# A change to a kernel

A Trainium2 kernel in Tile for eight cores. Each change is traced through the code before it is run; then its result is given, and at the end why.

## The inputs

From the reference program:

~~~python
D_MODEL = 2048
BATCH = 1
SEQ = 256
DEPTH = 2
GRID_W = 64
CTX_LEN = 256
GLA_HEADS = 4
GLA_DK = 256
GLA_DV = 256
GLA_KEY_W = GLA_HEADS * GLA_DK
GLA_VAL_W = GLA_HEADS * GLA_DV
GLA_GATE_RANK = 16
GLA_TAU = 16.0
GLA_CHUNK = 64
CONV_W = D_MODEL // 2
CONV_K = 3
POOL_W = D_MODEL
POOL_WINDOWS = (2, 4, 8, 16)
POOL_GROUP = POOL_W // len(POOL_WINDOWS)
E_SIZES = (GLA_KEY_W, GLA_VAL_W, GLA_GATE_RANK, GLA_GATE_RANK, GLA_KEY_W, GLA_VAL_W,
           CONV_W, CONV_W, CONV_W, CONV_W)
E_IN = sum(E_SIZES)
E_STATE_COLS = GLA_KEY_W + GLA_VAL_W + 2 * GLA_GATE_RANK
E_MIX = GLA_VAL_W + CONV_W
O_IN = 2 * POOL_W
LN_EPS = 1e-5
kernel_name = 'hybrid_gla_shortconv_pool_deepnorm_prefix'
_drawn_inputs = setup_float32
def setup_float32(seed: int = 0) -> dict:
    key = jax.random.key(0)
    ks = jax.random.split(key, 20)
    ne = (DEPTH + 1) // 2
    no = DEPTH // 2
    beta = (8.0 * DEPTH) ** -0.25
    def nrm(k, shape, s):
        return jax.random.normal(k, shape, jnp.float32) * s
    return {
        'x': nrm(ks[0], (BATCH, SEQ, D_MODEL), 1.0),
        'c': nrm(ks[1], (BATCH, D_MODEL), 1.0),
        'ctx': nrm(ks[2], (BATCH, CTX_LEN, D_MODEL), 1.0),
        'c_ctx': nrm(ks[3], (D_MODEL,), 1.0),
        'w_ada': nrm(ks[4], (DEPTH, D_MODEL, 3 * D_MODEL), 0.5 * D_MODEL ** -0.5),
        'b_ada': nrm(ks[5], (DEPTH, 3 * D_MODEL), 0.02),
        'ln_g': 1.0 + nrm(ks[6], (DEPTH, D_MODEL), 0.02),
        'ln_b': nrm(ks[7], (DEPTH, D_MODEL), 0.02),
        'w_in_e': nrm(ks[8], (ne, D_MODEL, E_IN), D_MODEL ** -0.5),
        'w_gate_f': nrm(ks[9], (ne, GLA_GATE_RANK, GLA_KEY_W), GLA_GATE_RANK ** -0.5),
        'b_gate_f': nrm(ks[10], (ne, GLA_KEY_W), 0.1),
        'w_gate_b': nrm(ks[11], (ne, GLA_GATE_RANK, GLA_KEY_W), GLA_GATE_RANK ** -0.5),
        'b_gate_b': nrm(ks[12], (ne, GLA_KEY_W), 0.1),
        'gla_norm_w': 1.0 + nrm(ks[13], (ne, GLA_DV), 0.02),
        'conv_w': nrm(ks[14], (ne, CONV_K, CONV_W), CONV_K ** -0.5),
        'w_out_e': nrm(ks[15], (ne, E_MIX, D_MODEL), beta * E_MIX ** -0.5),
        'w_in_o': nrm(ks[16], (no, D_MODEL, O_IN), D_MODEL ** -0.5),
        'w_pool': nrm(ks[17], (no, len(POOL_WINDOWS), POOL_GROUP, POOL_GROUP), POOL_GROUP ** -0.5),
        'pool_scale': 1.0 + nrm(ks[18], (no, POOL_W), 0.02),
        'w_out_o': nrm(ks[19], (no, POOL_W, D_MODEL), beta * POOL_W ** -0.5),
    }
def setup_float32(seed=0):
    import zlib
    import numpy as np
    out = dict(_drawn_inputs(seed))
    spreads = {}
    factors = {'ctx': 6.51,
     'c_ctx': 8.0,
     'b_ada': 6.833,
     'w_gate_f': 8.0,
     'b_gate_f': 8.0,
     'w_gate_b': 8.0,
     'b_gate_b': 8.0,
     'gla_norm_w': 48.163,
     'pool_scale': 49.293}
    for name, (base, spread) in spreads.items():
        noise = np.random.default_rng([zlib.crc32(name.encode()), seed]).standard_normal(out[name].shape)
        drawn = base * np.exp(spread * noise) if base else spread * noise
        out[name] = jnp.asarray(drawn.astype(out[name].dtype))
    for name, factor in factors.items():
        out[name] = (out[name] * factor).astype(out[name].dtype)
    return out
def setup_inputs():
    return {k: jnp.asarray(v).astype(jnp.bfloat16) for k, v in setup_float32(0).items()}
~~~

## The kernel

This version passes the check below. Parts that the changes do not touch are left out, as marked.

~~~python
import numpy as np
import ml_dtypes
from concourse import mybir
import concourse.bass as bass
from concourse.libnrt import PhysicalAddress, get_dma_mask_from_physical, logical_to_physical_core_id
BF = mybir.dt.bfloat16
F32 = mybir.dt.float32
ACT = mybir.ActivationFunctionType
ALU = mybir.AluOpType
AX = mybir.AxisListType
D = 2048
L = 256
KT = 16
EPS = 1e-5
ALPHA = 4.0 ** 0.25
SMALL = (1, 2, 4, 8, 16)
BIG = (32, 64, 128)
WINDOWS = (2, 4, 8, 16)
def input_shard_spec():
    every = ("core_a", "core_b", "hbm")
    return {
        "x": (None, None, every),
# ... lines 23 to 61 left out
def phys_of(arm, rank):
    base = arm.logical - arm.logical % 8
    return logical_to_physical_core_id(base + rank, arm.node_id_4)
# ... lines 65 to 68 left out
def arrivals(arm, rank):
    return bin(get_dma_mask_from_physical(phys_of(arm, rank), arm.pa.phys)).count("1")
def kernel(tc, ins, outs):
# ... lines 72 to 77 left out
    mg_d = nc.inline_tensor(mg_np, name="pool_mix_table")
    inv_d = nc.inline_tensor(inv_np, name="pool_count_table")
    PE, DVE, POOL, SP, SC = (mybir.EngineType.PE, mybir.EngineType.DVE, mybir.EngineType.Pool, mybir.EngineType.SP,
                             mybir.EngineType.Activation)
    sp = nc.sync.partition_id()
    with tc.sbuf_pool(name="sbuf", bufs=1) as pool, tc.psum_pool(name="psum", bufs=1) as ps, tc.manual_schedule():
        def sb(shape, dt, name, **kw):
            return pool.tile(shape, dt, name=name, **kw)
        def bank(name, i):
            return ps.tile([128, 512], F32, name=name, tag=f"bank{i}")
        def bankb(name, i):
            return ps.tile([128, 1024], BF, name=name, tag=f"bank{i}")
        mm = nc.tensor.matmul
        def warm(n):
            if n:
                w = bank("warm", 7)
                for _ in range(n):
                    mm(w[:], lhsT=wrm[:, 0:128], rhs=wrm[:], start=True, stop=True)
        tt_ = nc.vector.tensor_tensor
# ... lines 97 to 100 left out
        AB = sb([128, 2, 4, 256], BF, "AB")
        QG = sb([128, 2, 256], BF, "QG")
        CD = sb([128, 2, 2, 256], BF, "CD")
        ya_all = sb([128, 8, 256], BF, "ya_all")
        yb_all = sb([128, 8, 256], BF, "yb_all")
        o_recv = sb([128, 512], BF, "o_recv")
        mod1 = sb([128, 8, 4], F32, "mod1")
        t_all = [sb([128, 8, 256], BF, f"t_all{j}") for j in range(2)]
# ... lines 109 to 116 left out
        UX, UX1, UC, SAX, SAC, SB, SCD, SYA, SO, SYB, SM1, ST0, ST1, SST1, SZ, SZ0, SZ1, SSA, SSB, SGA, SGB = range(21)
        with tc.collective(replica_groups=group, shared_outs=shared, sems=21) as cc:
            S = cc.sems
            incs = {}
            def bcast(i, dst, src, pat):
                incs[i] = (cc.remote_dma_broadcast_einops(dst, src, remote_sem=S[i], repeat=pat), dst)
            def arrive(i):
                cc.wait_inc(S[i], incs[i][0], acquire=[incs[i][1]])
            def swap(sends, waits):
                for arm in tc.SwitchCoreId([POOL], n=128):
                    r = arm.logical % 8
                    for i, dst, src in sends:
                        cc.remote_dma(dst(r % 2), src(r % 2), remote_sem=S[i], **send_args(arm, r ^ 1))
                    for i, dst, *n in waits:
                        cc.wait_inc(S[i], arrivals(arm, r ^ 1) * (n[0] if n else 1), acquire=[dst(r % 2)])
            DEP = mybir.DependencyInfo(mybir.DependencyClass.Sync, mybir.DependencyReason.DATA)
            big = []
            def ld(out, in_, after=None, eng=None):
                i = (eng or nc.sync).dma_start(out=out, in_=in_)
                if after is not None:
                    for a in (after if isinstance(after, (list, tuple)) else [after]):
                        tc.add_manual_dep(i.ins, a.ins.name, DEP, reason="pace")
                return i
            def ldw(out, in_, after=None):
                deps = [big[-2]] if len(big) >= 2 else []
                if after is not None:
                    deps.append(after)
                big.append(ld(out, in_, after=deps))
# ... lines 145 to 147 left out
            ident = sb([128, 128], BF, "ident")
# ... lines 149 to 152 left out
            wB = sb([128, KT, 256], BF, "wB", tag="w8b")
            def halves(dst, src, after=None):
                v = src.rearrange("(k p) n -> p k n", p=128)
                for hh in range(2):
                    ldw(dst[:, 8 * hh:8 * hh + 8, :], v[:, 8 * hh:8 * hh + 8, :], after=after)
                    after = None
# ... lines 159 to 170 left out
            wv0 = [ins["w_ada"][0, :, bass.ds(a * D + sp * 256, 256)].rearrange("(k p) n -> p k n", p=128) for a in range(2)]
            def ld_ada(a, hh):
                big.append(ld(wada0[:, a, 8 * hh:8 * hh + 8, :], wv0[a][:, 8 * hh:8 * hh + 8, :]))
            wie = ins["w_in_e"][0]
# ... lines 175 to 201 left out
            ones_f = sb([128, 256], F32, "ones_f")
# ... lines 203 to 210 left out
            ident_f = sb([128, 128], F32, "ident_f")
# ... lines 212 to 242 left out
            cols = sb([128, 40], F32, "cols")
# ... lines 244 to 248 left out
            wBv = wie[:, bass.ds(2080 + par * 1024 + hd * 256, 256)].rearrange("(k p) n -> p k n", p=128)
            for hh in range(2):
                big.append(ld(wB[:, 8 * hh:8 * hh + 8, :], wBv[:, 8 * hh:8 * hh + 8, :], after=xev))
            bcast(UC, uTc[:], uo[1][:], "R p j f -> S p R j f")
            masks = sb([128, 11, 64], BF, "masks")
            ld(masks[:], mask_d[:], after=uev)
            wCD = sb([128, 2, KT, 256], BF, "wCD", tag="w16a")
            halves(wCD[:, 0], wie[:, bass.ds(5152 - par * 1024 + hd * 256, 256)])
            halves(wCD[:, 1], wie[:, bass.ds(6176 + par * 1024 + hd * 256, 256)])
            nla = [sb([128, 2, 256], F32, f"nla{v}") for v in range(2)]
            rT = [sb([64, 256], BF, f"rT{v}") for v in range(2)]
            gx = sb([128, 514], F32, "gx")
# ... lines 261 to 265 left out
            pend = []
            def fill(n):
                for _ in range(min(n, len(pend))):
                    f = pend.pop(0)
                    f()
            def ux(v, k):
                return uTx[k % 2][:, k // 2, :] if v == 0 else uTc[:, k // 2, k % 2, :]
            KORD = list(range(0, KT, 2)) + list(range(1, KT, 2))
# ... lines 274 to 280 left out
            def evac_r(v, aps):
                for t in range(2):
                    nc.vector.tensor_copy(out=rtk[v][:, t, 0:32], in_=aps[t][:, 256:288])
                    tt_(out=rtk[v][:, t, 32:64], in0=aps[t][:, 256:288], in1=rtk[v][:, t, 0:32], op=ALU.subtract)
            def evac_ab(v, aps):
                for t in range(2):
                    nc.scalar.copy(AB[:, bass.ds(acp, 1), 2 * v + t, :], aps[t][:, 0:256].unsqueeze(1))
            def gate_r(v):
                rp = bankb("rp", 1)
                for t in range(2):
                    nc.tensor.transpose(rp[0:64, 128 * t:128 * t + 128], rtk[v][:, t, :], ident[:])
                nc.scalar.copy(rT[v][:], rp[0:64, 0:256])
            def gate_zmm(v):
                zp = bank("zp", (2, 1)[v])
                for d in range(2):
                    mm(zp[:, 256 * d:256 * d + 256], lhsT=wg_bf[:, d, :], rhs=rT[v][:], start=True, stop=True)
                return zp
# ... lines 298 to 306 left out
            dfs = {}
            def level_diff(s, eng=None):
                sub = (eng or nc.vector).tensor_tensor
                nb = 128 // s
                df = sb([128, 2, 256], F32, f"df{s}", tag="df", bufs=8)
                opv = gop.rearrange("p (d b h s) -> p d b h s", d=2, b=nb, h=2)
                dfv = df[:].rearrange("p d (b h s) -> p d b h s", b=nb, h=2)
                ref = gref[:, :, s:257:2 * s].unsqueeze(3).to_broadcast([128, 2, nb, s])
                sub(out=dfv[:, :, :, 0, :], in0=ref, in1=opv[:, :, :, 0, :], op=ALU.subtract)
                sub(out=dfv[:, :, :, 1, :], in0=opv[:, :, :, 1, :], in1=ref, op=ALU.subtract)
                dfs[s] = df
# ... lines 318 to 320 left out
            tots = sb([128, 2], F32, "tots")
            def level_exp(s):
                des[s] = sb([128, 2, 256], BF, f"de{s}", tag="de", bufs=8)
                nc.scalar.activation(des[s][:], dfs[s][:], ACT.Exp, scale=-1.0 / 16)
            def projT(w, name, i):
                o = bank(name, i)
                for m in range(2):
                    for k in range(KT):
                        pend.append(lambda m=m, k=k: mm(o[:, 256 * m:256 * m + 256], lhsT=w[:, k, 128 * m:128 * m + 128], rhs=ux(0, k), start=k == 0, stop=k == KT - 1))
                return o
            kqk = sb([128, 3, 256], BF, "kqk")
            kcx = sb([128, 256], BF, "kcx")
            W = {}
            def level_mul(s, eng=None):
                mul = (eng or nc.vector).tensor_tensor
                nb = 128 // s
                w = sb([128, 2, 256], BF, f"wl{s}", tag="wl", bufs=8)
                wvw = w[:].rearrange("p d (b h s) -> p d b h s", b=nb, h=2)
                dev = des[s][:].rearrange("p d (b h s) -> p d b h s", b=nb, h=2)
                kv = kqk[:].rearrange("p d (b h s) -> p d b h s", b=nb, h=2)
                for h in range(2):
                    mul(out=wvw[:, :, :, h, :], in0=dev[:, :, :, h, :], in1=kv[:, h:h + 2, :, h, :], op=ALU.mult)
                W[s] = w
            cmb = sb([128, 11, 64], BF, "cmb")
            lev_ps = {}
            def score_mm(s):
                w = W[s]
                if s == 128:
                    mm(ab[:, 0, 128:256], lhsT=w[:, 0, 0:128], rhs=w[:, 0, 128:256], start=True, stop=True)
                    mm(ab[:, 1, 0:128], lhsT=w[:, 1, 128:256], rhs=w[:, 1, 0:128], start=True, stop=True)
                elif s == 64:
                    for t in range(2):
                        o = 128 * t
                        mm(ab[0:64, t, o + 64:o + 128], lhsT=w[:, 0, o:o + 64], rhs=w[:, 0, o + 64:o + 128], start=True, stop=True)
                        mm(ab[64:128, t, o:o + 64], lhsT=w[:, 1, o + 64:o + 128], rhs=w[:, 1, o:o + 64], start=True, stop=True)
                elif s == 32:
                    for t in range(2):
                        for h in range(2):
                            o, p0 = 128 * t + 64 * h, 64 * h
                            mm(ab[p0:p0 + 64, t, o:o + 64], lhsT=w[:, 0, o:o + 64], rhs=w[:, 0, o:o + 64], start=True, stop=True)
                    for t in range(2):
                        for h in range(2):
                            o, p0 = 128 * t + 64 * h, 64 * h
                            mm(ab[p0 + 32:p0 + 64, t, o:o + 32], lhsT=w[:, 1, o + 32:o + 64], rhs=w[:, 1, o:o + 32], start=True, stop=True)
                else:
                    n = SMALL[::-1].index(s)
                    c = bank("cps", 2 + n % 2)[:, 0:192].rearrange("p (a c) -> p a c", a=3)
                    lev_ps[s] = c
                    for t in range(2):
                        for b in range(4):
                            o = 128 * t + 32 * b
                            for d in range(2):
                                mm(c[32 * b:32 * b + 32, d, 32 * t:32 * t + 32], lhsT=w[:, d, o:o + 32], rhs=w[:, d, o:o + 32], start=True, stop=True)
                            if s == 16:
                                mm(c[32 * b:32 * b + 32, 2, 32 * t:32 * t + 32], lhsT=kqk[:, 0, o:o + 32], rhs=kqk[:, 1, o:o + 32], start=True, stop=True)
            def score_mask(s):
                n = SMALL[::-1].index(s)
                lo, hi = (0, 3) if n == 0 else (2 * n + 1, 2 * n + 3)
                tt_(out=cmb[:, lo:hi, :], in0=lev_ps[s][:, 0:hi - lo, :], in1=masks[:, lo:hi, :], op=ALU.mult)
            def score_sum(s):
                n = SMALL[::-1].index(s)
                lo, hi = (0, 3) if n == 0 else (2 * n + 1, 2 * n + 3)
                for i in range(lo, hi):
                    mm(red[:, 0:64], lhsT=ident[:], rhs=cmb[:, i, :], start=i == 0, stop=i == 10, skip_group_check=True)
# ... lines 385 to 397 left out
            nc.scalar.activation(pre[:], mhalf[:, 0:1], ACT.Exp)
            level_diff(128, nc.gpsimd)
            level_diff(32)
            level_diff(16)
            fill(64)
            bsend = sb([128, 256], BF, "bsend")
            nc.scalar.copy(bsend[:], bp[:, bass.ds((1 - acp) * 256, 256)])
            bev = nc.scalar.copy(QG[:, bass.ds(acp, 1), :], bp[:, bass.ds(acp * 256, 256)].unsqueeze(1))
            swap([(SB, lambda p: QG[:, p, :], lambda p: bsend[:])], [(SAX, lambda p: AB[:, 1 - p, 0:2, :])])
            woe = sb([128, KT, 256], BF, "woe")
            halves(woe, ins["w_out_e"][0], after=bev)
            wgt0 = sb([128, KT, 256], BF, "wgt0", tag="w8")
            halves(wgt0, ins["w_ada"][0, :, bass.ds(2 * D + sp * 256, 256)])
            level_exp(32)
            level_exp(16)
            a1 = proj_a(1)
            fill(11)
            kp = bankb("kp", 3)
            for t in range(2):
                nc.tensor.transpose(kp[:, 128 * t:128 * t + 128], AB[:, 0, t, bass.ds(pep * 128, 128)], ident[:])
            fill(11)
            level_diff(8)
            nc.vector.tensor_copy(out=kqk[:, 0, :], in_=kp[:, 0:256])
            nc.vector.tensor_copy(out=kqk[:, 2, :], in_=kp[:, 0:256])
            level_exp(8)
            level_diff(4)
            level_diff(64, nc.gpsimd)
            swap([], [(SB, lambda p: QG[:, 1 - p, :])])
            ts_(out=tots[:, 1:2], in0=gx[:, 513:514], scalar1=-1.0 / 16, scalar2=None, op0=ALU.mult)
            level_exp(4)
            ts_(out=kqk[:, 1, :], in0=QG[:, 0, :], scalar1=1.0 / 16, scalar2=None, op0=ALU.mult)
            abf = bank("ab", 0)
            ab = abf[:].rearrange("p (t i) -> p t i", t=2)
            red = bank("red", 7)
            level_mul(32)
            level_diff(2)
            level_exp(2)
            score_mm(32)
            fill(5)
            level_mul(16)
            level_diff(1)
            level_exp(1)
            score_mm(16)
            fill(64)
            level_mul(8)
            evac_r(1, a1)
            score_mm(8)
            cp_bank = projT(wCD[:, 0], "cp", 6)
            level_exp(128)
            level_exp(64)
            fill(3)
            gate_r(1)
            nc.scalar.activation(pre[:], mhalf[:, 0:1], ACT.Softplus)
            evac_ab(1, a1)
            score_mask(16)
            fill(3)
            z1 = gate_zmm(1)
            dp_bank = projT(wCD[:, 1], "dp", 4)
            score_sum(16)
            gate_act_z(1, z1)
# ... lines 458 to 460 left out
            wada1s = sb([128, 2, KT, 256], BF, "wada1s")
# ... lines 462 to 470 left out
            score_sum(4)
            level_mul(1)
            score_mask(2)
            score_mm(1)
            fill(3)
            score_sum(2)
            level_mul(64, nc.gpsimd)
            swap([], [(SAC, lambda p: AB[:, 1 - p, 2:4, :])])
            for a in range(2):
                halves(wada1s[:, a], ins["w_ada"][1, :, bass.ds(a * D + sp * 256, 256)])
            score_mask(1)
            score_mm(128)
            fill(3)
            score_sum(1)
            score_mm(64)
            gate_scan(1)
            ts_(out=tots[:, 0:1], in0=gc[:, 256:257], scalar1=-1.0 / 16, scalar2=None, op0=ALU.mult)
            nc.scalar.activation(kdec[:, 1, :], gc[:, 257:513], ACT.Exp, scale=-1.0 / 16)
            nc.scalar.activation(kdec[:, 0, :], gc[:, 1:257], ACT.Exp, scale=1.0 / 16, bias=tots[:, 0:1])
            kc = bankb("kc", 5)
            for t in range(2):
                nc.tensor.transpose(kc[:, 128 * t:128 * t + 128], AB[:, 0, 2 + t, bass.ds(pep * 128, 128)], ident[:])
            fill(12)
            st = [sb([128, 256], BF, f"st{i}") for i in range(2)]
            def abq(off):
                f = abf[:]
                return f[:, 0:512].rearrange("p (t w) -> p t w", t=4)[:, off:4 - off:3 - 2 * off, :]
            nc.scalar.copy(st[0][:].rearrange("p (t i) -> p t i", t=2), abq(0))
            nc.scalar.copy(st[1][:].rearrange("p (t i) -> p t i", t=2), abq(1))
            nc.scalar.activation(qdec[:, 0, :], gx[:, 1:257], ACT.Exp, scale=-1.0 / 16)
            nc.scalar.activation(qdec[:, 1, :], gx[:, 257:513], ACT.Exp, scale=1.0 / 16, bias=tots[:, 1:2])
# ... lines 502 to 527 left out
            os_ = [sb([128, 256], BF, f"os{t}", tag="ws", bufs=4) for t in range(2)]
            nc.scalar.copy(os_[0][:], op[0][:, 0:256])
            oev = nc.vector.tensor_copy(out=os_[1][:], in_=op[1][:, 0:256])
            swap([(SO, lambda p, t=t: o_recv[:, 256 * t:256 * t + 256], lambda p, t=t: os_[t][:]) for t in range(2)], [(SO, lambda p: o_recv[:], 2)])
            wio = [sb([128, KT, 256], BF, "wio0", tag="w8b"), sb([128, KT, 288], BF, "wio1", tag="wA")]
            wiov = [ins["w_in_o"][0, :, bass.ds(a * D + sp * 256, 256)].rearrange("(k p) n -> p k n", p=128) for a in range(2)]
            def ld_wio(a, hh, after=None):
                ldw(wio[a][:, 8 * hh:8 * hh + 8, 0:256], wiov[a][:, 8 * hh:8 * hh + 8, :], after=after)
            ld_wio(0, 0)
            ld_wio(0, 1)
            fill(64)
            cds = sb([128, 2, 256], BF, "cds", tag="wl", bufs=8)
            def evac_cd(i, b_):
                cdev = nc.scalar.copy(cds[:, i, :], b_[:, bass.ds((1 - acp) * 256, 256)])
                nc.scalar.copy(CD[:, bass.ds(acp, 1), i, :], b_[:, bass.ds(acp * 256, 256)].unsqueeze(1))
                return cdev
            evac_cd(0, cp_bank)
            gbs = sb([128, 256], F32, "gbs", tag="de", bufs=8)
# ... lines 546 to 551 left out
            for t in range(2):
                tt_(out=o_sum[t][:], in0=op[t][:, 0:256], in1=o_recv[:, 256 * t:256 * t + 256], op=ALU.add)
                nc.scalar.activation(o_sq[:], o_sum[t][:], ACT.Square, accum_out=ssq[:, t:t + 1])
            cdev = evac_cd(1, dp_bank)
            mgt = sb([128, 2, 256], BF, "mgt")
            ld(mgt[:], mg_d[bass.ds(hd, 1), :, :].rearrange("o (a p) t -> p (o a) t", p=128), after=cdev)
            invb = sb([128, 256], F32, "invb")
            ld(invb[:], inv_d[bass.ds(hd, 1), :].to_broadcast([128, 256]), after=cdev)
            sv = sb([128, 2], F32, "sv")
            ts_(out=sv[:], in0=ssq[:], scalar1=1.0 / 256, scalar2=EPS, op0=ALU.mult, op1=ALU.add)
            rr = sb([128, 2], F32, "rr")
            nc.gpsimd.tensor_tensor(out=rr[:], in0=sv[:], in1=mhalf[:, 0:2], op=ALU.pow)
            swap([(SCD, lambda p: CD[:, p], lambda p: cds[:])], [])
            on = sb([128, 2, 128], BF, "on")
            otp = bankb("otp", 2)
# ... lines 567 to 590 left out
            cv = sb([128, 4, 64], F32, "cv", tag="de", bufs=8)
            tt_(out=uc[:].rearrange("p r c -> p (r c)"), in0=CD[:, 0, 0, :], in1=CD[:, 0, 1, :], op=ALU.mult)
            stt(out=cv[:].rearrange("p r c -> p (r c)"), in0=CD[:, 0, 0, :], scalar=cols[:, 36:37], in1=CD[:, 0, 1, :], op0=ALU.mult, op1=ALU.mult)
            stt(out=cv[:, :, 1:64], in0=uc[:, :, 0:63], scalar=cols[:, 35:36], in1=cv[:, :, 1:64], op0=ALU.mult, op1=ALU.add)
            stt(out=cv[:, :, 0:63], in0=uc[:, :, 1:64], scalar=cols[:, 37:38], in1=cv[:, :, 0:63], op0=ALU.mult, op1=ALU.add)
            gab = sb([128, 256], F32, "gab", tag="de", bufs=8)
            nc.gpsimd.tensor_tensor(out=gab[:], in0=gas[:], in1=CD[:, 1, 0, :], op=ALU.mult)
            gt0 = sb([128, 2], F32, "gt0")
            tt_(out=gt0[:], in0=gp[:, 0:2], in1=cb[:, 4:6], op=ALU.add)
            m1s = sb([128, 4], F32, "m1s")
            tt_(out=m1s[:], in0=gp[:, 2:6], in1=cb[:, 6:10], op=ALU.add)
            ya = sb([128, 256], BF, "ya")
            yaev = tt_(out=ya[:], in0=gab[:], in1=cv[:].rearrange("p r c -> p (r c)"), op=ALU.mult)
            bcast(SYA, ya_all[:], ya[:], "R p f -> S p R f")
            bcast(SM1, mod1[:], m1s[:], "R p a -> S p R a")
            ld_wio(1, 0, yaev)
            ld_wio(1, 1, yaev)
            warm(3)
            arrive(SYB)
            o0 = [bank("o0", 0), bank("o0", 4)]
            for j in range(2):
                for r in range(8):
                    mm(o0[j][:, 0:256], lhsT=woe[:, r, 128 * j:128 * j + 128], rhs=yb_all[:, r, :], start=r == 0, stop=False)
            arrive(SYA)
            arrive(SM1)
            gmo = sb([128, 2], F32, "gmo")
            tt_(out=gmo[:], in0=m1s[:, 2:4], in1=cols[:, bass.ds(dv * 2, 2)], op=ALU.mult)
            gg = sb([128, 2], F32, "gg")
            tt_(out=gg[:], in0=gt0[:], in1=gmo[:], op=ALU.mult)
            axg = sb([128, 2, 256], F32, "axg", tag="df", bufs=8)
            for j in range(2):
                nc.scalar.mul(axg[:, j, :], ax[:, j, :], gmo[:, j:j + 1])
            tm = [sb([128, 256], BF, f"tm{j}") for j in range(2)]
            tf = [sb([128, 256], F32, f"tf{j}", tag="df", bufs=8) for j in range(2)]
            tsq = [sb([128, 256], BF, f"tsq{j}") for j in range(2)]
            tb = [sb([128, 256], BF, f"tb{j}") for j in range(2)]
            for j in range(2):
                for r in range(8):
                    mm(o0[j][:, 0:256], lhsT=woe[:, 8 + r, 128 * j:128 * j + 128], rhs=ya_all[:, r, :], start=False, stop=r == 7)
                stt(out=tm[j][:], in0=o0[j][:, 0:256], scalar=gg[:, j:j + 1], in1=axg[:, j, :], op0=ALU.mult, op1=ALU.add)
                bcast(ST0 + j, t_all[j][:], tm[j][:], "R p f -> S p R f")
            gm = sb([128, 8, 2, 2], F32, "gm")
            lng = cols[:, 0:16].rearrange("p (r j) -> p r j", j=2)
            lnbc = cols[:, 16:32].rearrange("p (r j) -> p r j", j=2)
            tt_(out=gm[:, :, :, 0], in0=mod1[:, :, 2:4], in1=lng, op=ALU.mult)
            tt_(out=gm[:, :, :, 1], in0=mod1[:, :, 2:4], in1=lnbc, op=ALU.mult)
            tt_(out=gm[:, :, :, 1], in0=gm[:, :, :, 1], in1=mod1[:, :, 0:2], op=ALU.add)
            gmb = sb([128, KT, 2], BF, "gmb")
            nc.vector.tensor_copy(out=gmb[:], in_=gm[:].rearrange("p r j c -> p (r j) c"))
            for j in range(2):
                stt(out=tf[j][:], in0=o0[j][:, 0:256], scalar=gt0[:, j:j + 1], in1=ax[:, j, :], op0=ALU.mult, op1=ALU.add)
                nc.scalar.activation(tsq[j][:], tf[j][:], ACT.Square)
                if j == 0:
                    nc.scalar.copy(tb[j][:], tf[j][:])
                else:
                    nc.vector.tensor_copy(out=tb[j][:], in_=tf[j][:])
            csp = bank("csp", 2)
            for a in range(2):
                for m in range(2):
                    for k in range(KT):
                        mm(csp[:, 4 * a + 2 * m:4 * a + 2 * m + 2], lhsT=wio[a][:, k, 128 * m:128 * m + 128], rhs=gmb[:, k, :], start=k == 0, stop=k == KT - 1)
            cst = sb([128, 4, 2], BF, "cst")
            nc.vector.tensor_copy(out=cst[:], in_=csp[:, 0:8].rearrange("p (m c) -> p m c", c=2))
            s1p = bank("s1p", 6)
            for q, src in enumerate((tb, tsq)):
                for t in range(2):
                    for j in range(2):
                        mm(s1p[:, 2 * q + t:2 * q + t + 1], lhsT=src[j][:, 128 * t:128 * t + 128], rhs=ones_bf[:, 0:1], start=j == 0, stop=j == 1)
            st1 = sb([128, 4], F32, "st1")
            sev = nc.vector.tensor_copy(out=st1[:], in_=s1p[:, 0:4])
            bcast(SST1, st1_all[:], st1[:], "R p f -> S p R f")
            lnb = sb([128, 4, 256], BF, "lnb")
            for i, nm in enumerate(("ln_g", "ln_b")):
                for l in range(2):
                    ld(lnb[:, 2 * l + i, :], ins[nm][l:l + 1, bass.ds(sp * 256, 256)].to_broadcast([128, 256]), after=sev)
            g1row = sb([1, 256], BF, "g1row")
            ld(g1row[:], ins["b_ada"][1:2, bass.ds(2 * D + sp * 256, 256)])
            wpl = sb([128, 4, 256], BF, "wpl")
            for h in range(2):
                half = par if h == 0 else (1 - par)
                ld(wpl[:, 2 * h:2 * h + 2, :],
                   ins["w_pool"][0, bass.ds(hd, 1), bass.ds(half * 256, 256), bass.ds(par * 256, 256)].rearrange("o (k p) n -> p (o k) n", p=128), after=sev)
            wada1g = sb([128, 2, KT, 256], BF, "wada1g", tag="w16a")
            halves(wada1g[:, 0], ins["w_ada"][1, :, bass.ds(2 * D + sp * 256, 256)], after=sev)
            woo = sb([128, KT, 256], BF, "woo", tag="w8")
            halves(woo, ins["w_out_o"][0])
            ctp = bankb("ctp", 5)
            for m in range(4):
                nc.tensor.transpose(ctp[0:2, 128 * m:128 * m + 128], cst[:, m, :], ident[:])
            csc = sb([2, 512], BF, "csc")
            nc.vector.tensor_copy(out=csc[:], in_=ctp[0:2, 0:512])
            a1p = bank("a1p", 3)
            for t in range(2):
                for j in range(2):
                    nc.tensor.transpose(a1p[:, 256 * t + 128 * j:256 * t + 128 * j + 128], tf[j][:, 128 * t:128 * t + 128], ident_f[:])
            a1r = sb([128, 512], F32, "a1r")
            nc.scalar.copy(a1r[:], a1p[:])
            arrive(ST0)
            arrive(ST1)
            arrive(SST1)
            xp = [bank("xp", 1), bank("xp", 3)]
            for j in range(2):
                for t in range(2):
                    for r in range(8):
                        mm(xp[t][:, 0:256], lhsT=t_all[j][:, r, 128 * t:128 * t + 128], rhs=wio[0][:, 2 * r + j, :], start=j == 0 and r == 0, stop=False, skip_group_check=True)
            def moments(src, name, k):
                tot = sb([128, 4], F32, name + "tot")
                nc.vector.tensor_reduce(out=tot[:], in_=src[:].rearrange("p r f -> p f r"), axis=AX.X, op=ALU.add)
                m2 = sb([128, 2], F32, name + "m2")
                stt(out=m2[:], in0=tot[:, 0:2], scalar=-k / (float(D) * D), in1=tot[:, 0:2], op0=ALU.mult, op1=ALU.mult)
                nmu = sb([128, 2], F32, name + "nmu")
                ts_(out=nmu[:], in0=tot[:, 0:2], scalar1=-1.0 / D, scalar2=None, op0=ALU.mult)
                ve = sb([128, 2], F32, name + "ve")
                stt(out=ve[:], in0=tot[:, 2:4], scalar=k / D, in1=m2[:], op0=ALU.mult, op1=ALU.add)
                ts_(out=ve[:], in0=ve[:], scalar1=0.0, scalar2=EPS * k, op0=ALU.max, op1=ALU.add)
                rstd = sb([128, 2], F32, name + "rstd")
                nc.gpsimd.tensor_tensor(out=rstd[:], in0=ve[:], in1=mhalf[:, 0:2], op=ALU.pow)
                return nmu, ve, rstd
# ... lines 709 to 712 left out
            dg1 = sb([128, 2, 128], F32, "dg1", tag="de", bufs=8)
# ... lines 714 to 717 left out
            def gfill(n):
                for _ in range(min(n, len(gpend))):
                    m, j, r = gpend.pop(0)
                    mm(gtp[m][:, 0:256], lhsT=wio[1][:, 2 * r + j, 128 * m:128 * m + 128], rhs=t_all[j][:, r, :], start=j == 0 and r == 0, stop=False, skip_group_check=True)
                    if j == 1 and r == 7:
                        mm(gtp[m][:, 0:256], lhsT=csc[:, 256 + 128 * m:256 + 128 * m + 128], rhs=nmT[:], start=False, stop=True, skip_group_check=True)
            nmp = bankb("nmp", 0)
            for t in range(2):
                nc.tensor.transpose(nmp[0:2, 128 * t:128 * t + 128], nms[:, t, :], ident[:])
            nmT = sb([2, 256], BF, "nmT")
            nc.vector.tensor_copy(out=nmT[:], in_=nmp[0:2, 0:256])
            gfill(3)
            xpb0 = sb([128, 256], BF, "xpb0", tag="wl", bufs=8)
            xpb1 = sb([128, 256], BF, "xpb1")
            for t in range(2):
                mm(xp[t][:, 0:256], lhsT=nmT[:, 128 * t:128 * t + 128], rhs=csc[:, 0:256], start=False, stop=True, skip_group_check=True)
            ts_(out=xpb0[:], in0=xp[0][:, 0:256], scalar1=rs1[:, 0:1], scalar2=None, op0=ALU.mult)
            nc.scalar.mul(xpb1[:], xp[1][:, 0:256], rs1[:, 1:2])
            lng2 = sb([128, 256], F32, "lng2")
            nc.gpsimd.tensor_scalar(out=lng2[:], in0=lnb[:, 2, :], scalar1=float(D) ** 0.5, scalar2=None, op0=ALU.mult)
            lna = sb([128, 2, 256], F32, "lna")
            nc.gpsimd.tensor_scalar(out=lna[:], in0=lnb[:, 0:2, :], scalar1=ALPHA, scalar2=None, op0=ALU.mult)
            rbp = bank("rbp", 5)
            for t in range(2):
                mm(rbp[:, 128 * t:128 * t + 128], lhsT=ones_f[:, 0:128], rhs=dg1[:, t, :], start=True, stop=True)
            zp = [bank("zp", 0), bank("zp", 2)]
            for j in range(2):
                for t in range(2):
                    mm(zp[j][:, 0:256], lhsT=(xpb0, xpb1)[t][:, 128 * j:128 * j + 128], rhs=mgt[:, t, :], start=t == 0, stop=t == 1)
            z_send = [sb([128, 256], BF, f"z_send{j}", tag="ws", bufs=4) for j in range(2)]
            nc.vector.tensor_copy(out=z_send[0][:], in_=zp[0][:, 0:256])
            nc.scalar.copy(z_send[1][:], zp[1][:, 0:256])
            swap([(SZ, lambda p, j=j: z_recv[:, j, :], lambda p, j=j: z_send[j][:]) for j in range(2)], [(SZ, lambda p: z_recv[:], 2)])
            rb1 = sb([128, 256], F32, "rb1", tag="de", bufs=8)
            nc.scalar.copy(rb1[:], rbp[:, 0:256])
            gfill(18)
            pp = [bank("pp", 3), bank("pp", 0)]
            gs = [sb([128, 256], F32, f"gs{j}", tag="de", bufs=8) for j in range(2)]
            zz = [sb([128, 256], BF, f"zz{j}") for j in range(2)]
            def gate_act(j):
                gpre = sb([128, 256], F32, f"gpre{j}", tag="df", bufs=8)
                tt_(out=gpre[:], in0=gtp[j][:, 0:256], in1=rb1[:], op=ALU.mult)
                nc.scalar.activation(gpre[:], gpre[:], ACT.Silu)
                stt(out=gs[j][:], in0=gpre[:], scalar=cols[:, 38 + j:39 + j], in1=invb[:], op0=ALU.mult, op1=ALU.mult)
# ... lines 762 to 771 left out
            ppi = sb([128, 256], F32, "ppi", tag="df", bufs=8)
            stt(out=ppi[:], in0=pp[1][:, 0:256], scalar=cols[:, 39:40], in1=invb[:], op0=ALU.mult, op1=ALU.mult)
            gpre1 = sb([128, 256], F32, "gpre1", tag="df", bufs=8)
            tt_(out=gpre1[:], in0=gtp[1][:, 0:256], in1=rb1[:], op=ALU.mult)
            nc.scalar.activation(gpre1[:], gpre1[:], ACT.Silu)
            tt_(out=zz[1][:], in0=ppi[:], in1=gpre1[:], op=ALU.mult)
            bcast(SZ1, z_all[1][:], zz[1][:], "R p f -> S p R f")
            a1 = [sb([128, 256], F32, f"a1{t}", tag="df", bufs=8) for t in range(2)]
            def residual(t):
                stt(out=a1[t][:], in0=a1r[:, 256 * t:256 * t + 256], scalar=nmu1[:, t:t + 1], in1=lna[:, 0, :], op0=ALU.add, op1=ALU.mult)
                stt(out=a1[t][:], in0=a1[t][:], scalar=rs1[:, t:t + 1], in1=lna[:, 1, :], op0=ALU.mult, op1=ALU.add)
            g1p = bank("g1p", 2)
            for k in range(KT):
                mm(g1p[:, 0:256], lhsT=sil[:, k, 0:1].to_broadcast([128, 128]), rhs=wada1g[:, 0, k, :], start=k == 0, stop=False)
            mm(g1p[:, 0:256], lhsT=ones_bf[0:1, :], rhs=g1row[:], start=False, stop=True)
            gt1 = sb([128, 256], F32, "gt1", tag="wl", bufs=8)
# ... lines 788 to 825 left out
~~~

## The check

Each version is built for the chip and then run in the instruction-level simulator with its race detector on. The run must end, and the outputs must be finite and agree with the reference within bounds. A version can fail by a data race, a semaphore race, a deadlock, NaN or inf, wrong values, a read of memory that it has not written, or a refusal by the build. The simulator fills memory that was never written with NaN and refuses most reads of bytes that still belong to an earlier tile. Tile gives a tile its slot at its first write; tiles of one tag take their slots in the order in which the code first writes them, while other ready work may be reordered; a deadlock over slots is found when the kernel is built.

## Change 1, to the kernel above

~~~diff
--- before.py
+++ after.py
@@ -254,7 +254,6 @@
             ld(masks[:], mask_d[:], after=uev)
             wCD = sb([128, 2, KT, 256], BF, "wCD", tag="w16a")
             halves(wCD[:, 0], wie[:, bass.ds(5152 - par * 1024 + hd * 256, 256)])
-            halves(wCD[:, 1], wie[:, bass.ds(6176 + par * 1024 + hd * 256, 256)])
             nla = [sb([128, 2, 256], F32, f"nla{v}") for v in range(2)]
             rT = [sb([64, 256], BF, f"rT{v}") for v in range(2)]
             gx = sb([128, 514], F32, "gx")
@@ -403,9 +402,10 @@
             bsend = sb([128, 256], BF, "bsend")
             nc.scalar.copy(bsend[:], bp[:, bass.ds((1 - acp) * 256, 256)])
             bev = nc.scalar.copy(QG[:, bass.ds(acp, 1), :], bp[:, bass.ds(acp * 256, 256)].unsqueeze(1))
+            halves(wCD[:, 1], wie[:, bass.ds(6176 + par * 1024 + hd * 256, 256)], after=bev)
             swap([(SB, lambda p: QG[:, p, :], lambda p: bsend[:])], [(SAX, lambda p: AB[:, 1 - p, 0:2, :])])
             woe = sb([128, KT, 256], BF, "woe")
-            halves(woe, ins["w_out_e"][0], after=bev)
+            halves(woe, ins["w_out_e"][0])
             wgt0 = sb([128, KT, 256], BF, "wgt0", tag="w8")
             halves(wgt0, ins["w_ada"][0, :, bass.ds(2 * D + sp * 256, 256)])
             level_exp(32)
@@ -415,31 +415,31 @@
             kp = bankb("kp", 3)
             for t in range(2):
                 nc.tensor.transpose(kp[:, 128 * t:128 * t + 128], AB[:, 0, t, bass.ds(pep * 128, 128)], ident[:])
-            fill(11)
+            fill(15)
             level_diff(8)
             nc.vector.tensor_copy(out=kqk[:, 0, :], in_=kp[:, 0:256])
             nc.vector.tensor_copy(out=kqk[:, 2, :], in_=kp[:, 0:256])
             level_exp(8)
-            level_diff(4)
+            swap([], [(SB, lambda p: QG[:, 1 - p, :])])
             level_diff(64, nc.gpsimd)
-            swap([], [(SB, lambda p: QG[:, 1 - p, :])])
             ts_(out=tots[:, 1:2], in0=gx[:, 513:514], scalar1=-1.0 / 16, scalar2=None, op0=ALU.mult)
-            level_exp(4)
             ts_(out=kqk[:, 1, :], in0=QG[:, 0, :], scalar1=1.0 / 16, scalar2=None, op0=ALU.mult)
             abf = bank("ab", 0)
             ab = abf[:].rearrange("p (t i) -> p t i", t=2)
             red = bank("red", 7)
             level_mul(32)
+            level_diff(4)
+            level_exp(4)
+            score_mm(32)
+            fill(3)
+            level_mul(16)
             level_diff(2)
             level_exp(2)
-            score_mm(32)
-            fill(5)
-            level_mul(16)
-            level_diff(1)
-            level_exp(1)
             score_mm(16)
             fill(64)
             level_mul(8)
+            level_diff(1)
+            level_exp(1)
             evac_r(1, a1)
             score_mm(8)
             cp_bank = projT(wCD[:, 0], "cp", 6)
@@ -447,8 +447,8 @@
             level_exp(64)
             fill(3)
             gate_r(1)
+            evac_ab(1, a1)
             nc.scalar.activation(pre[:], mhalf[:, 0:1], ACT.Softplus)
-            evac_ab(1, a1)
             score_mask(16)
             fill(3)
             z1 = gate_zmm(1)
@@ -476,8 +476,9 @@
             score_sum(2)
             level_mul(64, nc.gpsimd)
             swap([], [(SAC, lambda p: AB[:, 1 - p, 2:4, :])])
-            for a in range(2):
-                halves(wada1s[:, a], ins["w_ada"][1, :, bass.ds(a * D + sp * 256, 256)])
+            wav = [ins["w_ada"][1, :, bass.ds(a * D + sp * 256, 256)].rearrange("(k p) n -> p k n", p=128) for a in range(2)]
+            for a, hh in ((0, 0), (0, 1), (1, 0)):
+                ldw(wada1s[:, a, 8 * hh:8 * hh + 8, :], wav[a][:, 8 * hh:8 * hh + 8, :])
             score_mask(1)
             score_mm(128)
             fill(3)
@@ -487,10 +488,11 @@
             ts_(out=tots[:, 0:1], in0=gc[:, 256:257], scalar1=-1.0 / 16, scalar2=None, op0=ALU.mult)
             nc.scalar.activation(kdec[:, 1, :], gc[:, 257:513], ACT.Exp, scale=-1.0 / 16)
             nc.scalar.activation(kdec[:, 0, :], gc[:, 1:257], ACT.Exp, scale=1.0 / 16, bias=tots[:, 0:1])
+            fill(8)
             kc = bankb("kc", 5)
             for t in range(2):
                 nc.tensor.transpose(kc[:, 128 * t:128 * t + 128], AB[:, 0, 2 + t, bass.ds(pep * 128, 128)], ident[:])
-            fill(12)
+            fill(4)
             st = [sb([128, 256], BF, f"st{i}") for i in range(2)]
             def abq(off):
                 f = abf[:]
@@ -533,8 +535,7 @@
             wiov = [ins["w_in_o"][0, :, bass.ds(a * D + sp * 256, 256)].rearrange("(k p) n -> p k n", p=128) for a in range(2)]
             def ld_wio(a, hh, after=None):
                 ldw(wio[a][:, 8 * hh:8 * hh + 8, 0:256], wiov[a][:, 8 * hh:8 * hh + 8, :], after=after)
-            ld_wio(0, 0)
-            ld_wio(0, 1)
+            ldw(wada1s[:, 1, 8:16, :], wav[1][:, 8:16, :], after=oev)
             fill(64)
             cds = sb([128, 2, 256], BF, "cds", tag="wl", bufs=8)
             def evac_cd(i, b_):
@@ -552,11 +553,7 @@
             for t in range(2):
                 tt_(out=o_sum[t][:], in0=op[t][:, 0:256], in1=o_recv[:, 256 * t:256 * t + 256], op=ALU.add)
                 nc.scalar.activation(o_sq[:], o_sum[t][:], ACT.Square, accum_out=ssq[:, t:t + 1])
-            cdev = evac_cd(1, dp_bank)
-            mgt = sb([128, 2, 256], BF, "mgt")
-            ld(mgt[:], mg_d[bass.ds(hd, 1), :, :].rearrange("o (a p) t -> p (o a) t", p=128), after=cdev)
-            invb = sb([128, 256], F32, "invb")
-            ld(invb[:], inv_d[bass.ds(hd, 1), :].to_broadcast([128, 256]), after=cdev)
+            ld_wio(0, 0, evac_cd(1, dp_bank))
             sv = sb([128, 2], F32, "sv")
             ts_(out=sv[:], in0=ssq[:], scalar1=1.0 / 256, scalar2=EPS, op0=ALU.mult, op1=ALU.add)
             rr = sb([128, 2], F32, "rr")
@@ -595,16 +592,16 @@
             stt(out=cv[:, :, 0:63], in0=uc[:, :, 1:64], scalar=cols[:, 37:38], in1=cv[:, :, 0:63], op0=ALU.mult, op1=ALU.add)
             gab = sb([128, 256], F32, "gab", tag="de", bufs=8)
             nc.gpsimd.tensor_tensor(out=gab[:], in0=gas[:], in1=CD[:, 1, 0, :], op=ALU.mult)
+            ya = sb([128, 256], BF, "ya")
+            yaev = tt_(out=ya[:], in0=gab[:], in1=cv[:].rearrange("p r c -> p (r c)"), op=ALU.mult)
+            bcast(SYA, ya_all[:], ya[:], "R p f -> S p R f")
             gt0 = sb([128, 2], F32, "gt0")
             tt_(out=gt0[:], in0=gp[:, 0:2], in1=cb[:, 4:6], op=ALU.add)
             m1s = sb([128, 4], F32, "m1s")
             tt_(out=m1s[:], in0=gp[:, 2:6], in1=cb[:, 6:10], op=ALU.add)
-            ya = sb([128, 256], BF, "ya")
-            yaev = tt_(out=ya[:], in0=gab[:], in1=cv[:].rearrange("p r c -> p (r c)"), op=ALU.mult)
-            bcast(SYA, ya_all[:], ya[:], "R p f -> S p R f")
             bcast(SM1, mod1[:], m1s[:], "R p a -> S p R a")
+            ld_wio(0, 1, yaev)
             ld_wio(1, 0, yaev)
-            ld_wio(1, 1, yaev)
             warm(3)
             arrive(SYB)
             o0 = [bank("o0", 0), bank("o0", 4)]
@@ -620,6 +617,14 @@
             axg = sb([128, 2, 256], F32, "axg", tag="df", bufs=8)
             for j in range(2):
                 nc.scalar.mul(axg[:, j, :], ax[:, j, :], gmo[:, j:j + 1])
+            gm = sb([128, 8, 2, 2], F32, "gm")
+            lng = cols[:, 0:16].rearrange("p (r j) -> p r j", j=2)
+            lnbc = cols[:, 16:32].rearrange("p (r j) -> p r j", j=2)
+            tt_(out=gm[:, :, :, 0], in0=mod1[:, :, 2:4], in1=lng, op=ALU.mult)
+            tt_(out=gm[:, :, :, 1], in0=mod1[:, :, 2:4], in1=lnbc, op=ALU.mult)
+            tt_(out=gm[:, :, :, 1], in0=gm[:, :, :, 1], in1=mod1[:, :, 0:2], op=ALU.add)
+            gmb = sb([128, KT, 2], BF, "gmb")
+            nc.vector.tensor_copy(out=gmb[:], in_=gm[:].rearrange("p r j c -> p (r j) c"))
             tm = [sb([128, 256], BF, f"tm{j}") for j in range(2)]
             tf = [sb([128, 256], F32, f"tf{j}", tag="df", bufs=8) for j in range(2)]
             tsq = [sb([128, 256], BF, f"tsq{j}") for j in range(2)]
@@ -629,14 +634,6 @@
                     mm(o0[j][:, 0:256], lhsT=woe[:, 8 + r, 128 * j:128 * j + 128], rhs=ya_all[:, r, :], start=False, stop=r == 7)
                 stt(out=tm[j][:], in0=o0[j][:, 0:256], scalar=gg[:, j:j + 1], in1=axg[:, j, :], op0=ALU.mult, op1=ALU.add)
                 bcast(ST0 + j, t_all[j][:], tm[j][:], "R p f -> S p R f")
-            gm = sb([128, 8, 2, 2], F32, "gm")
-            lng = cols[:, 0:16].rearrange("p (r j) -> p r j", j=2)
-            lnbc = cols[:, 16:32].rearrange("p (r j) -> p r j", j=2)
-            tt_(out=gm[:, :, :, 0], in0=mod1[:, :, 2:4], in1=lng, op=ALU.mult)
-            tt_(out=gm[:, :, :, 1], in0=mod1[:, :, 2:4], in1=lnbc, op=ALU.mult)
-            tt_(out=gm[:, :, :, 1], in0=gm[:, :, :, 1], in1=mod1[:, :, 0:2], op=ALU.add)
-            gmb = sb([128, KT, 2], BF, "gmb")
-            nc.vector.tensor_copy(out=gmb[:], in_=gm[:].rearrange("p r j c -> p (r j) c"))
             for j in range(2):
                 stt(out=tf[j][:], in0=o0[j][:, 0:256], scalar=gt0[:, j:j + 1], in1=ax[:, j, :], op0=ALU.mult, op1=ALU.add)
                 nc.scalar.activation(tsq[j][:], tf[j][:], ACT.Square)
@@ -644,13 +641,24 @@
                     nc.scalar.copy(tb[j][:], tf[j][:])
                 else:
                     nc.vector.tensor_copy(out=tb[j][:], in_=tf[j][:])
-            csp = bank("csp", 2)
-            for a in range(2):
+            cst = [sb([128, 2, 2], BF, f"cst{a}") for a in range(2)]
+            csc = [sb([2, 256], BF, f"csc{a}") for a in range(2)]
+            def colsum(a):
+                csp = bank("csp", 2)
                 for m in range(2):
                     for k in range(KT):
-                        mm(csp[:, 4 * a + 2 * m:4 * a + 2 * m + 2], lhsT=wio[a][:, k, 128 * m:128 * m + 128], rhs=gmb[:, k, :], start=k == 0, stop=k == KT - 1)
-            cst = sb([128, 4, 2], BF, "cst")
-            nc.vector.tensor_copy(out=cst[:], in_=csp[:, 0:8].rearrange("p (m c) -> p m c", c=2))
+                        mm(csp[:, 2 * m:2 * m + 2], lhsT=wio[a][:, k, 128 * m:128 * m + 128], rhs=gmb[:, k, :], start=k == 0, stop=k == KT - 1)
+                nc.vector.tensor_copy(out=cst[a][:], in_=csp[:, 0:4].rearrange("p (m c) -> p m c", c=2))
+            def colsum_t(a):
+                ctp = bankb("ctp", (5, 1)[a])
+                for m in range(2):
+                    nc.tensor.transpose(ctp[0:2, 128 * m:128 * m + 128], cst[a][:, m, :], ident[:])
+                nc.vector.tensor_copy(out=csc[a][:], in_=ctp[0:2, 0:256])
+            colsum(0)
+            a1p = bank("a1p", 3)
+            for t in range(2):
+                for j in range(2):
+                    nc.tensor.transpose(a1p[:, 256 * t + 128 * j:256 * t + 128 * j + 128], tf[j][:, 128 * t:128 * t + 128], ident_f[:])
             s1p = bank("s1p", 6)
             for q, src in enumerate((tb, tsq)):
                 for t in range(2):
@@ -658,7 +666,15 @@
                         mm(s1p[:, 2 * q + t:2 * q + t + 1], lhsT=src[j][:, 128 * t:128 * t + 128], rhs=ones_bf[:, 0:1], start=j == 0, stop=j == 1)
             st1 = sb([128, 4], F32, "st1")
             sev = nc.vector.tensor_copy(out=st1[:], in_=s1p[:, 0:4])
+            colsum_t(0)
+            a1r = sb([128, 512], F32, "a1r")
+            nc.scalar.copy(a1r[:], a1p[:])
             bcast(SST1, st1_all[:], st1[:], "R p f -> S p R f")
+            ld_wio(1, 1, sev)
+            mgt = sb([128, 2, 256], BF, "mgt")
+            ld(mgt[:], mg_d[bass.ds(hd, 1), :, :].rearrange("o (a p) t -> p (o a) t", p=128), after=sev)
+            invb = sb([128, 256], F32, "invb")
+            ld(invb[:], inv_d[bass.ds(hd, 1), :].to_broadcast([128, 256]), after=sev)
             lnb = sb([128, 4, 256], BF, "lnb")
             for i, nm in enumerate(("ln_g", "ln_b")):
                 for l in range(2):
@@ -671,28 +687,18 @@
                 ld(wpl[:, 2 * h:2 * h + 2, :],
                    ins["w_pool"][0, bass.ds(hd, 1), bass.ds(half * 256, 256), bass.ds(par * 256, 256)].rearrange("o (k p) n -> p (o k) n", p=128), after=sev)
             wada1g = sb([128, 2, KT, 256], BF, "wada1g", tag="w16a")
-            halves(wada1g[:, 0], ins["w_ada"][1, :, bass.ds(2 * D + sp * 256, 256)], after=sev)
+            halves(wada1g[:, 0], ins["w_ada"][1, :, bass.ds(2 * D + sp * 256, 256)])
             woo = sb([128, KT, 256], BF, "woo", tag="w8")
             halves(woo, ins["w_out_o"][0])
-            ctp = bankb("ctp", 5)
-            for m in range(4):
-                nc.tensor.transpose(ctp[0:2, 128 * m:128 * m + 128], cst[:, m, :], ident[:])
-            csc = sb([2, 512], BF, "csc")
-            nc.vector.tensor_copy(out=csc[:], in_=ctp[0:2, 0:512])
-            a1p = bank("a1p", 3)
-            for t in range(2):
-                for j in range(2):
-                    nc.tensor.transpose(a1p[:, 256 * t + 128 * j:256 * t + 128 * j + 128], tf[j][:, 128 * t:128 * t + 128], ident_f[:])
-            a1r = sb([128, 512], F32, "a1r")
-            nc.scalar.copy(a1r[:], a1p[:])
             arrive(ST0)
             arrive(ST1)
             arrive(SST1)
             xp = [bank("xp", 1), bank("xp", 3)]
-            for j in range(2):
-                for t in range(2):
-                    for r in range(8):
-                        mm(xp[t][:, 0:256], lhsT=t_all[j][:, r, 128 * t:128 * t + 128], rhs=wio[0][:, 2 * r + j, :], start=j == 0 and r == 0, stop=False, skip_group_check=True)
+            def xp_mm(j, t):
+                for r in range(8):
+                    mm(xp[t][:, 0:256], lhsT=t_all[j][:, r, 128 * t:128 * t + 128], rhs=wio[0][:, 2 * r + j, :], start=j == 0 and r == 0, stop=False, skip_group_check=True)
+            xp_mm(0, 0)
+            xp_mm(0, 1)
             def moments(src, name, k):
                 tot = sb([128, 4], F32, name + "tot")
                 nc.vector.tensor_reduce(out=tot[:], in_=src[:].rearrange("p r f -> p f r"), axis=AX.X, op=ALU.add)
@@ -720,37 +726,43 @@
                     m, j, r = gpend.pop(0)
                     mm(gtp[m][:, 0:256], lhsT=wio[1][:, 2 * r + j, 128 * m:128 * m + 128], rhs=t_all[j][:, r, :], start=j == 0 and r == 0, stop=False, skip_group_check=True)
                     if j == 1 and r == 7:
-                        mm(gtp[m][:, 0:256], lhsT=csc[:, 256 + 128 * m:256 + 128 * m + 128], rhs=nmT[:], start=False, stop=True, skip_group_check=True)
+                        mm(gtp[m][:, 0:256], lhsT=csc[1][:, 128 * m:128 * m + 128], rhs=nmT[:], start=False, stop=True, skip_group_check=True)
+            xp_mm(1, 0)
             nmp = bankb("nmp", 0)
             for t in range(2):
                 nc.tensor.transpose(nmp[0:2, 128 * t:128 * t + 128], nms[:, t, :], ident[:])
             nmT = sb([2, 256], BF, "nmT")
             nc.vector.tensor_copy(out=nmT[:], in_=nmp[0:2, 0:256])
-            gfill(3)
+            xp_mm(1, 1)
             xpb0 = sb([128, 256], BF, "xpb0", tag="wl", bufs=8)
             xpb1 = sb([128, 256], BF, "xpb1")
             for t in range(2):
-                mm(xp[t][:, 0:256], lhsT=nmT[:, 128 * t:128 * t + 128], rhs=csc[:, 0:256], start=False, stop=True, skip_group_check=True)
+                mm(xp[t][:, 0:256], lhsT=nmT[:, 128 * t:128 * t + 128], rhs=csc[0][:], start=False, stop=True, skip_group_check=True)
             ts_(out=xpb0[:], in0=xp[0][:, 0:256], scalar1=rs1[:, 0:1], scalar2=None, op0=ALU.mult)
             nc.scalar.mul(xpb1[:], xp[1][:, 0:256], rs1[:, 1:2])
+            gfill(4)
             lng2 = sb([128, 256], F32, "lng2")
             nc.gpsimd.tensor_scalar(out=lng2[:], in0=lnb[:, 2, :], scalar1=float(D) ** 0.5, scalar2=None, op0=ALU.mult)
             lna = sb([128, 2, 256], F32, "lna")
             nc.gpsimd.tensor_scalar(out=lna[:], in0=lnb[:, 0:2, :], scalar1=ALPHA, scalar2=None, op0=ALU.mult)
-            rbp = bank("rbp", 5)
-            for t in range(2):
-                mm(rbp[:, 128 * t:128 * t + 128], lhsT=ones_f[:, 0:128], rhs=dg1[:, t, :], start=True, stop=True)
             zp = [bank("zp", 0), bank("zp", 2)]
             for j in range(2):
                 for t in range(2):
                     mm(zp[j][:, 0:256], lhsT=(xpb0, xpb1)[t][:, 128 * j:128 * j + 128], rhs=mgt[:, t, :], start=t == 0, stop=t == 1)
+            rbp = bank("rbp", 5)
+            for t in range(2):
+                mm(rbp[:, 128 * t:128 * t + 128], lhsT=ones_f[:, 0:128], rhs=dg1[:, t, :], start=True, stop=True)
             z_send = [sb([128, 256], BF, f"z_send{j}", tag="ws", bufs=4) for j in range(2)]
             nc.vector.tensor_copy(out=z_send[0][:], in_=zp[0][:, 0:256])
             nc.scalar.copy(z_send[1][:], zp[1][:, 0:256])
             swap([(SZ, lambda p, j=j: z_recv[:, j, :], lambda p, j=j: z_send[j][:]) for j in range(2)], [(SZ, lambda p: z_recv[:], 2)])
             rb1 = sb([128, 256], F32, "rb1", tag="de", bufs=8)
             nc.scalar.copy(rb1[:], rbp[:, 0:256])
-            gfill(18)
+            gfill(4)
+            colsum(1)
+            gfill(6)
+            colsum_t(1)
+            gfill(6)
             pp = [bank("pp", 3), bank("pp", 0)]
             gs = [sb([128, 256], F32, f"gs{j}", tag="de", bufs=8) for j in range(2)]
             zz = [sb([128, 256], BF, f"zz{j}") for j in range(2)]
~~~

### Trace

1. Hunks in order.
   - (a) The `wCD[:, 1]` load moves to just after `bev`, and `woe` loses its `after`.
   - (b) Level order: the SB wait comes before `level_diff(64)`; diffs and exps 4, 2 and 1 come later; fills become 15 and 3 (tags df, de, wl).
   - (c) `evac_ab(1, a1)` moves ahead of the Softplus.
   - (d) `wada1s` is loaded as three quarters, with the fourth after `oev`.
   - (e) `fill(12)` is split 8 + 4 around the `kc` transposes (bank 5).
   - (f) The `wio` quarters, `mgt` and `invb` load later, on `cdev`, `yaev` and `sev`.
   - (g) `ya` and its SYA broadcast come before `gt0` and `m1s`; `gm`/`gmb` move up.
   - (h) `csp`/`cst`/`csc` become per-`a` tiles, with `colsum` on bank 2 and `colsum_t` on banks 5 and 1; `a1p` (bank 3) moves up.
   - (i) `xp` is split into `xp_mm`, `rbp` moves after `zp`, and the gfills become 4, 4, 6, 6.

2. Hunk (a): can `dp` read `wCD[:, 1]` before it is loaded? Its matmuls enter `pend` at `dp_bank = projT(wCD[:, 1], "dp", 4)`, well after the moved `halves(..., after=bev)`, so the write is earlier in the code and the read depends on it. `bev` needs only `bp`, so the sync queue is not held behind a consumer of this load. `woe`'s first half waits on `big[-2]`, the first half of `wCD[:, 1]`, which itself waits on `bev`; pacing survives. `wCD` keeps one slot of w16a, first written by `wCD[:, 0]`, and `wada1g` takes it only after both halves have been read.

3. Hunk (b), names first. `level_exp(s)` needs `dfs[s]`. The diffs now run 128, 32, 16, 8, 64, 4, 2, 1; the exps run 32, 16, 8, 4, 2, 1, 128, 64. Each exp follows its diff. `level_mul` 32, 16 and 8 follow exps 32, 16 and 8, and follow `kqk[:, 1]`. The `kqk[:, 1]` copy reads `QG[:, 0, :]` after the SB wait, which acquires `QG[:, 1 - p, :]`.

   Could df slots lock up, since df64 is first written on GpSimd behind the SB wait and precedes df4? There are eight levels and eight slots, so df4 need not wait for any level's release. The SB send is in the previous swap on every core, ahead of this wait, so each peer's increment comes without depending on it. The de order is the same as before.

4. Fill counts around `a1`. The fill arguments after `proj_a(1)` summed to 11 + 11 + 5 + 64 = 91; they now sum to 11 + 15 + 3 + 64 = 93. `proj_a` is left out, but the drain ahead of `evac_r(1, a1)` is no smaller. `level_mul(16)` still precedes `score_mm(16)`, and `level_mul(8)` precedes `score_mm(8)`. Banks 2 and 3 for `cps` keep their order; `kp` in bank 3 is read by the two `kqk` copies before `score_mm(8)` reaches that bank.

5. Hunks (c) and (e). The Softplus writes `pre` from `mhalf`; `evac_ab` reads `a1` and writes `AB`. They share no bytes, so swapping them on the scalar engine changes no value. The fills 8 + 4 equal 12 and only place `pend` matmuls ahead of `kc`; those target banks 6 and 4, while `kc` is bank 5.

6. Hunk (d): the quarters (0,0), (0,1), (1,0), then `wada1s[:, 1, 8:16, :]`, cover 2 × 16 k-blocks. Is the last quarter written before its reader? `m1s` reads `gp[:, 2:6]`, but the matmuls that fill `gp` are not printed (lines 502 to 527, 546 to 551 or 567 to 590). The printed consumer comes well after `oev`, so nothing printed reads too early. `oev` depends on `op`, and no printed step on the way to it needs this quarter.

7. Hunk (f), as a sync-queue cycle test. `ld_wio(0, 0, evac_cd(1, dp_bank))` receives the returned `cdev`, which needs `dp` and so `wCD[:, 1]`, queued earlier. `ld_wio(0, 1, yaev)` and `ld_wio(1, 0, yaev)` need `CD` and `gas`. `ld_wio(1, 1, sev)` needs `s1p`; ahead of that on the tensor engine stands `colsum(0)`, which reads only `wio[0]`, and both of its halves are queued before. No cycle forms. `mgt` is first read by the `zp` matmuls and `invb` by `gate_act`, both after their loads.

8. Hunk (g): `gm` now reads `mod1` after `arrive(SM1)`, before `tm`. Does that make a cross-core cycle, since ST0 now sits behind SM1 on the vector engine? Each core sends SM1 from `m1s` before it reaches that wait, and `m1s` needs neither SM1 nor ST0. Semaphore numbers and counts are unchanged, and SYA is still sent before SM1.

9. Hunk (h), banks. `csp` for `a=0` is in bank 2, copied to `cst[0]`; then `zp[1]` takes bank 2 and is copied to `z_send[1]`; then `csp` for `a=1`; then `g1p`. Each later tile takes the bank after the earlier one's reader. `ctp` for `a=0` is in bank 5, before `rbp`. `ctp` for `a=1` is in bank 1, after `xp[0]`, whose last reader is the `xpb0` line.

   Could `gtp` (allocation left out) occupy bank 1? In the earlier version `gfill(3)` opened `gtp[0]` while `xp[0]` in bank 1 was still unfinished, so `gtp[0]` is elsewhere. `gtp[1]`'s bank is not printed, yet its first pop comes after `gtp[0]`'s if `m` is outermost, and Tile orders tiles of one bank by release. `a1p` in bank 3 is read into `a1r` before `xp[1]` starts there.

   In `csp`, the `m=1` start clears written bits over the 2 KiB bank, not data, as the Trainium skill's PSUM page states. The `m=0` group is already closed with its last k, so its sums stay.

10. Shapes: `cst[a][:, m, :]` is [128, 2], transposed into two partitions × 128 columns; two of them fill 256 bf16 columns, and `csc[a]` is [2, 256]. The `xp` closing matmul uses `csc[0][:]`, and `gfill` uses `csc[1][:, 128 * m:...]`, matching the old columns 0:256 and 256:512.

11. Is `csc[1]` read before `colsum_t(1)` writes it? The closing matmul occurs when the popped entry has `j == 1 and r == 7`. With 16 entries per `m`, the earliest that can complete is pop 16 when each `m` runs j then r; with j outermost it is pop 24. Pops before `colsum_t(1)` are 4 + 4 + 6 = 14, and the last `gfill(6)` reaches 20. The building list is left out, but for either natural order the write comes first.

    The first four pops use `wio[1]` blocks 0, 2, 4 and 6; pop 5 uses block 8, from `ld_wio(1, 1, sev)`, queued earlier. The total before `pp` is now 20 against 21, so one more entry is left to unseen lines 762 to 771, before `gpre1` reads `gtp[1]`. Whether they drain everything is not shown.

12. Hunk (i): `xp_mm(0,0)` and `(0,1)` start the groups at `j == 0 and r == 0`. `(1,0)` and `(1,1)` add without a start, and the `nmT` matmul closes both. They are in banks 1 and 3, while `nmp` in between is bank 0, so no written bits of the open groups are cleared. `t_all[1]` is read after `arrive(ST1)`. `rbp` still precedes its reader, `rb1`.

13. Weighing: nothing printed leads to a failure. The riskiest new access is the read of `csc[1]` in `gfill`, closed by `colsum_t(1)` standing before the `gfill(6)` that reaches pop 16. What remains open is unseen: the readers of the last `wada1s` quarter and the final `gpend` drain. The forecast is a pass.

Verdict before the run: it passes the check (chance of passing: 82 in 100).

### Result

The version passed the check.

## Why change 1 passed

A near version read memory that it had not written, or went out of bounds:

~~~text
concourse.bass_interp.WorkerFailure: Worker process crashed during simulation: 1 (exit code 1), 2 (exit code 1), 3 (exit code 1), 4 (exit code 1), 5 (exit code 1), 6 (exit code 1), 7 (exit code 1), 8 (exit code 1)
Worker 1 raised RuntimeError: Attempt to read data for sbuf tensor csc1_2442 (id: 134) accessed memory that's uninitialized
(The other workers' errors are in this exception's `raised`, and on stderr.)
~~~

From that version to this one:

~~~diff
--- before.py
+++ after.py
@@ -651,5 +651,5 @@
                 nc.vector.tensor_copy(out=cst[a][:], in_=csp[:, 0:4].rearrange("p (m c) -> p m c", c=2))
             def colsum_t(a):
-                ctp = bankb("ctp", 5)
+                ctp = bankb("ctp", (5, 1)[a])
                 for m in range(2):
                     nc.tensor.transpose(ctp[0:2, 128 * m:128 * m + 128], cst[a][:, m, :], ident[:])
@@ -759,5 +759,9 @@
             rb1 = sb([128, 256], F32, "rb1", tag="de", bufs=8)
             nc.scalar.copy(rb1[:], rbp[:, 0:256])
-            gfill(12)
+            gfill(4)
+            colsum(1)
+            gfill(6)
+            colsum_t(1)
+            gfill(6)
             pp = [bank("pp", 3), bank("pp", 0)]
             gs = [sb([128, 256], F32, f"gs{j}", tag="de", bufs=8) for j in range(2)]
@@ -785,6 +789,4 @@
             tt_(out=zz[1][:], in0=ppi[:], in1=gpre1[:], op=ALU.mult)
             bcast(SZ1, z_all[1][:], zz[1][:], "R p f -> S p R f")
-            colsum(1)
-            colsum_t(1)
             a1 = [sb([128, 256], F32, f"a1{t}", tag="df", bufs=8) for t in range(2)]
             def residual(t):
~~~

The easiest place to break is the new tile `csc[1]`. Its only reader is the closing matmul in `gfill`, `lhsT=csc[1][:, 128 * m:128 * m + 128]`, emitted for the entry with `j == 1 and r == 7`. Its only writer is the `tensor_copy` in `colsum_t(1)`. The rule, from the code and the message: Tile takes its dependences from the order in which the code writes the instructions, so a read written ahead of its producer waits for nothing.

Here 4 + 4 + 6 = 14 entries are popped before `colsum_t(1)`. With sixteen entries per `m`, the first close is at pop 16 if `m` is outermost, inside the last `gfill(6)`. The `gpend` list is not printed; with `j` outermost and `r` innermost the first close would be pop 24.

The near version had `gfill(12)` instead, 16 pops in all with the earlier `gfill(4)`, and left `colsum(1)` and `colsum_t(1)` until after `bcast(SZ1, ...)`. That is also after `gpre1` reads `gtp[1]`, so the closes stood ahead of the write. The message names tensor `csc1_2442` as uninitialized, which matches this one reader. The first close being pop 16 is likely, not shown. How the faulty version behaves on a chip was not run.

The trace in hindsight. Step 11 decided it: it asked whether `csc[1]` is read before `colsum_t(1)`, counted 14 pops before the write and 20 in all by the end of the last `gfill(6)`, and the near version's message confirms that this was the live risk.

Step 3 is false in "df64 is first written on GpSimd behind the SB wait": `cc.wait_inc` by default executes nothing and holds no engine; later accesses of the acquired `QG` slice wait. Its slot conclusion, eight levels in eight slots, still stands.

Steps 4, 6, 9 and 11 rested partly on left-out lines: `proj_a`, the matmuls into `gp`, the bank of `gtp[1]` and the building of `gpend`. The pass settles, for the simulator, the last `wada1s` quarter and the final drain of `gpend`.

To carry over. When a shared tile is split and one half's producer is moved later among queued, popped matmuls, count the pops ahead of the producer and compare them with the first pop whose side branch reads that half.
